# A change to a kernel

A Trainium2 kernel in raw Bass. Each change is traced through the code before it is run; then its result is given, and at the end why.

## The inputs

From the reference program:

~~~python
D_MODEL = 1024
BATCH = 1
SEQ = 512
DEPTH = 2
CTX_LEN = 256
GRID_W = 64
HEAD_DIM = 64
N_HEADS = D_MODEL // HEAD_DIM
CONV_CH = D_MODEL // 2
FOURIER_CH = D_MODEL // 2
FOURIER_GROUP = 64
CONV_WIDTH = 3
WIN_ROWS = 8
WIN_COLS = 16
D_FF = 4 * D_MODEL
N_MOD = 6
EPS = 1e-6
N_META = 16
BLOCK = 128
META_PAD = BLOCK - N_META
ROPE_THETA = 10000.0
NORM_EPS = 1e-6
NEG_INF = -1e30
SWA_HEADS = D_MODEL // (2 * HEAD_DIM)
SWA_KV_HEADS = SWA_HEADS // 4
SWA_GROUP = SWA_HEADS // SWA_KV_HEADS
SWA_WINDOW = 128
SWA_WIDTH = SWA_HEADS * HEAD_DIM
SWA_KV_WIDTH = SWA_KV_HEADS * HEAD_DIM
CONV_CHANNELS = D_MODEL // 2
CONV_WIDTH_2 = 31
CONV_LN_EPS = 1e-5
SB_HEADS = D_MODEL // HEAD_DIM
SB_WIDTH = SB_HEADS * HEAD_DIM
AB_SPLITS = (SWA_WIDTH, SWA_KV_WIDTH, SWA_KV_WIDTH, SWA_WIDTH, 2 * CONV_CHANNELS, CONV_CHANNELS)
AB_IN = sum(AB_SPLITS)
AB_MIX = SWA_WIDTH + CONV_CHANNELS
SB_SPLITS = (SB_WIDTH, SB_WIDTH, SB_WIDTH, SB_WIDTH)
SB_IN = sum(SB_SPLITS)
def setup_inputs(seed=0):
    out = dict(first_inputs(seed))
    for name, value in second_inputs(seed + 1).items():
        if name != "x":
            out[name + "_2"] = value
    return out
def setup_inputs(seed=0):
    import zlib
    import numpy as np
    out = dict(_drawn_inputs(seed))
    spreads = {}
    factors = {'norm_mix_g': 3.977,
     'norm_mlp_g': 17.908,
     'na_q_g': 200.0,
     'na_k_g': 200.0,
     'na_rpb': 200.0,
     'ab_sinks_2': 200.0,
     'ab_conv_ln_b_2': 200.0,
     'meta_tokens_2': 5.068,
     'ab_pre_norm_2': 40.083,
     'ab_conv_b_2': 64.0,
     'ab_conv_ln_g_2': 64.0,
     'ab_post_norm_2': 64.0,
     'sb_pre_norm_2': 56.862,
     'sb_post_norm_2': 64.0,
     'ctx': 6.788,
     'c_ctx': 6.223,
     'na_w_qkv': 5.338,
     'na_w_out': 5.375}
    for name, (base, spread) in spreads.items():
        noise = np.random.default_rng([zlib.crc32(name.encode()), seed]).standard_normal(out[name].shape)
        drawn = base * np.exp(spread * noise) if base else spread * noise
        out[name] = __import__('jax').numpy.asarray(drawn.astype(out[name].dtype))
    for name, factor in factors.items():
        out[name] = (out[name] * factor).astype(out[name].dtype)
    return out
~~~

## The kernel

This version passes the check below. Parts that the changes do not touch are left out, as marked.

~~~python
from contextlib import ExitStack
import numpy as np
import concourse.bass as bass
from concourse import mybir
F32 = mybir.dt.float32
F32R = mybir.dt.float32r
ALU = mybir.AluOpType
ACT = mybir.ActivationFunctionType
AX_X = mybir.AxisListType.X
P = 128
D = 1024
KT_D = D // P
NX = 512
NC = 256
NM = 16
N1 = NX + NC
N2 = NX + NM
HD = 64
# ... lines 19 to 21 left out
D_FF = 4 * D
CHUNKS = D_FF // 512
HALF = D // 2
TAPS = 31
# ... lines 26 to 29 left out
TW = 1024
# ... lines 31 to 34 left out
TILES = []
ADA_FIRST = 16
# ... lines 37 to 39 left out
def ada_after_up(layer, c, i):
    if layer == 1:
        return []
    tiles = [(q, kk) for q in ada_quads(c) for kk in range(4)]
    first = i if c else i - 1
    return tiles[2 * first:2 * first + 2] if first >= 0 else []
# ... lines 46 to 63 stand in the diff
        t(("out1", m))
# ... lines 65 to 72 stand in the diff
    for layer in range(2):
        if layer == 1:
            for i in range(8):
                t(("q1", i))
# ... lines 77 to 82 left out
        up(layer, 0)
# ... lines 84 to 102 left out
    for m in range(KT_D):
        t(("out4", m))
# ... lines 105 to 114 stand in the diff
def _groups():
    g = GROUPS.append
    def norm(r):
        g(("normc", r))
        g(("norm", r))
    g(("adaf", 0))
    norm(0)
    for i in range(16):
        g(("in1", i))
        if i == 1:
            g(("adaf", 1))
# ... lines 126 to 137 stand in the diff
        g(("out1", m))
    def up(layer, c):
        for i in range(4):
            g(("up", layer, c, i))
            for q, kk in ada_after_up(layer, c, i):
                if kk == 0:
                    g(("adaq", 1, q))
# ... lines 145 to 198 left out
GROUP = {key: i for i, key in enumerate(GROUPS)}
# ... lines 200 to 206 left out
    at = 0
# ... lines 208 to 213 left out
NVEC = _vec()
CON = {}
def _con():
    at = 0
# ... lines 218 to 222 left out
NCON = _con()
# ... lines 224 to 227 left out
def build(nc, stream, xT, ctxT, metaT, vecs, consts, d64, ropes, rpb, out):
    with ExitStack() as ctx:
        def sb(name, shape, dt=F32, scope=ctx):
            return scope.enter_context(nc.sbuf_tensor(name, shape, dt))
        def sem(name):
            return ctx.enter_context(nc.semaphore(name))
        def sems(name, n):
            return [sem(f"{name}{i}") for i in range(n)]
        XT = sb("XT", [P, KT_D, N1])
        raw = sb("raw", [P, 4, TW])
        WH = sb("WH", [P, 4, TW], F32R)
        WL = sb("WL", [P, 4, TW], F32R)
        S = sb("S", [P, 4 * SW])
        vec = sb("vec", [P, NVEC])
        con = sb("con", [P, NCON])
# ... lines 243 to 248 left out
        def v(name, j=None, n=1):
            at, width = VEC[name]
            return vec[:, at:at + width] if j is None else vec[:, at + j:at + j + n]
        def c_(name):
            at, width = CON[name]
            return con[:, at:at + width]
        with ExitStack() as s:
            HH1 = sb("HH1", [P, KT_D, N1], F32R, s)
            with ExitStack() as s2:
                sb("below_first_rows", [P, 4, N1], F32, s2)
                first_rows = sb("first_rows", [P, 4, 512], F32, s2)
# ... lines 260 to 270 stand in the diff
            cond = sb("cond", [P, KT_D, 32], F32, s)
        with ExitStack() as s:
            with ExitStack() as s2:
                QT1 = sb("QT1", [P, KT_D, NX], F32, s2)
            OH2 = sb("OH2", [P, KT_D, NX], F32R, s)
            KT1 = sb("KT1", [P, KT_D, N1], F32, s)
            V1 = sb("V1", [P, 6, D], F32, s)
            with ExitStack() as s2:
                HH2 = sb("HH2", [P, KT_D, N1], F32R, s2)
                HL2 = sb("HL2", [P, KT_D, N1], F32R, s2)
# ... lines 281 to 323 left out
        def pair(g):
            q, kind = g % 4, GROUPS[g][0]
            flat = ps[:, 2 * q:2 * q + 2, :].rearrange("p b n -> p (b n)")
# ... lines 327 to 333 stand in the diff
        SWA_W = 2 * P + NM
        SWA_P = [S[:, i * SWA_W:(i + 1) * SWA_W] for i in range(3)]
# ... lines 336 to 339 left out
        SB_OM = (S[:, 2 * N2:3 * N2], con[:, spent:spent + N2])
# ... lines 341 to 343 left out
        NA_MASKED = [XT[:, :, at:at + 96].rearrange("p r (a c) -> p r a c", a=3) for at in (NX, NX + 96)]
        NA_STEPS = [(m, e, t) for m in range(KT_D) for e in range(2) for t in range(4)]
        SWA_STEPS = [(b, h) for b in range(5) for h in range(SWA_HEADS)]
        SB_STEPS = [(m, b, e) for m in range(KT_D) for b in range(4) for e in range(2)]
        half = TAPS // 2 + 1
# ... lines 349 to 375 left out
        def sem(name):
            return ctx.enter_context(nc.semaphore(name))
        def sems(name, n):
            return [sem(f"{name}{i}") for i in range(n)]
        raw_loaded = sems("raw_loaded", 4)
        hi_done = sems("hi_done", 4)
# ... lines 382 to 387 stand in the diff
        ps_free = sems("ps_free", 4)
        const_in = sem("const_in")
        d64_in = sem("d64_in")
        x_in = sem("x_in")
# ... lines 392 to 462 left out
        ones_set = sem("ones_set")
        stored = sem("stored")
# ... lines 465 to 471 stand in the diff
        NORM_MOD = [(0, 0), (0, 3), (1, 0), (1, 3), None, None]
        X_GROUP = [None, lambda j: GROUP["out1", j], lambda j: GROUP["down", 0, CHUNKS - 1, j],
                   lambda j: GROUP["out2", j], lambda j: GROUP["down", 1, CHUNKS - 1, j], None]
# ... lines 475 to 479 left out
        def wait_x(eng, r, j):
            if r == 0:
                eng.wait_ge(x_in, 32)
            elif r == 5:
                eng.wait_ge(x_done, j + 1)
            else:
                eng.wait_ge(ps_free[X_GROUP[r](j) % 4], turn(X_GROUP[r](j)) + 1)
            if r == 4:
                eng.wait_ge(meta_in, 16)
        def mod_col(layer, sec, j, e):
            at = 2 * (KT_D * sec + j) + e
# ... lines 491 to 497 stand in the diff
            return [x[:, h:h + 4, :] for x in ((GH1, GL1), (GH3, GL3))[layer]]
        def mlp_steps(eng, layer, up, down):
            up(layer, 0, None)
            with eng.Fori(0, CHUNKS // 2 - 1) as q:
                up(layer, 1, q)
                down(layer, 0, q)
                up(layer, 2, q)
                down(layer, 1, q)
            up(layer, CHUNKS - 1, None)
            down(layer, CHUNKS - 2, None)
# ... lines 508 to 510 left out
        def last_group(n):
# ... lines 512 to 514 left out
            if kind == "down":
                return GROUP[TILES[n][:3] + (2 * i + 1,)]
            if kind == "pw":
                return GROUP["pw", 2 * i + 1]
            if kind == "dft":
                return GROUP["dft2", 3]
            if kind in ("q1", "k1"):
                return GROUP["qk1", i + 8 * (kind == "k1")]
            return GROUP[TILES[n]]
        block = ctx.enter_context(nc.Block())
# ... lines 525 to 546 stand in the diff
                    sp.wait_ge(bias_done, 3 * (h - 1))
                for r in range(8):
                    at = RPB_PAD + h * RPB_R * RPB_C + r * RPB_C - 16
# ... lines 550 to 556 stand in the diff
            for w in range(4):
                for t in range(6):
                    g = GROUP["v1", w, t]
                    sp.wait_ge(ps_free[g % 4], turn(g) + 1)
            for t in range(3):
                sp.dma_start(V1s[0:64, t, :], V1[64:128, t, :]).then_inc(v_shift, 16)
                sp.dma_start(V1s[64:128, t, :], V1[0:64, t + 1, :]).then_inc(v_shift, 16)
            for h in range(2, HEADS):
# ... lines 565 to 572 stand in the diff
                else:
                    sp.wait_ge(x_done, KT_D + m // 2 + 1)
                sp.dma_start(out[m * P:(m + 1) * P, :], XT[:, m, 0:NX]).then_inc(stored, 16)
            sp.wait_ge(stored, 16 * KT_D)
# ... lines 577 to 586 stand in the diff
                n, y = ((N2, Y3), (NX, Y5))[layer]
                for m in range(0, KT_D, 1 + layer):
                    pool.wait_ge(post_t, KT_D * layer + m + 1)
                    nc.gpsimd.tensor_tensor(XT[:, m, 0:n], XT[:, m, 0:n], y[:, m, 0:n], ALU.add).then_inc(x_done, 1)
# ... lines 591 to 599 left out
            def rotate(i):
                g = GROUP["rot", i]
                pool.wait_ge(ps_full[g % 4], turn(g) + 1)
# ... lines 603 to 605 left out
                pool.wait_ge(ps_free[g % 4], turn(g) + 1)
                pool.wait_ge(rope_cos, i + 1)
                nc.gpsimd.tensor_tensor(dst, dst, t, ALU.add).then_inc(rope_done, 1)
            def split_tiles(first, last):
# ... lines 610 to 616 stand in the diff
                    mask_bias(k // 4 + 1, [k % 4])
                pool.wait_ge(r_done, k + 1)
# ... lines 619 to 622 left out
            n = attention
            for i in range(5):
                split_tiles(n, TILE["in3", 12 + i] + 1)
# ... lines 626 to 635 left out
            between = (TILE["out3", KT_D - 1] + 4) // 4 * 4
            split_tiles(sinks, between)
            post_add(0)
            split_tiles(between, SB_LOWER[0])
            split_tiles(SB_LOWER[-1] + 1, NT)
            post_add(1)
        @block.scalar
# ... lines 643 to 653 stand in the diff
                    elif kind == "g4" or kind in ("q4", "k4") and i:
                        last = ("g", i) if kind == "g4" else ("q" if kind == "q4" else "k1", i - 1)
                        act.wait_ge(side_full, SIDE_AT[last] + 1)
                    else:
                        g = last_group(n - 4)
                        act.wait_ge(ps_full[g % 4], turn(g, q, sg) + 1)
                nc.scalar.activation(WH[:, slot, :], raw[:, slot, :], ACT.Copy).then_inc(hi_done[slot], 1)
            def ahead(n, q=None, st=0, sg=0):
                if n + AHEAD < NT:
                    upper(n + AHEAD, q, st, sg)
            def full(g, q=None, sg=0):
# ... lines 665 to 680 stand in the diff
                    ins = nc.scalar.activation(ROOT[0:rows, a:b], pair(g)[0:rows, a:b], ACT.Sqrt, bias=c_("eps")[0:rows])
                ins.then_inc(ps_free[g % 4], 1)
            def square(r, j):
                n = NORM_N[r]
                wait_x(act, r, j)
                if j >= 3:
# ... lines 687 to 697 stand in the diff
                    t = (S0, S1)[j % 2]
                    if NORM_MOD[r] is None:
                        nc.scalar.activation(hh[:, j, 0:n], t[:, 0:n], ACT.Copy).then_inc(h_hi, 1)
                        continue
                    layer, sec = NORM_MOD[r]
                    if n > NX:
                        nc.scalar.activation(hh[:, j, NX:n], t[:, NX:n], ACT.Identity, bias=mod_col(layer, sec, j, 1))
                    o, i = hh[:, j, 0:NX], t[:, 0:NX]
# ... lines 706 to 713 stand in the diff
                if i < 4:
                    full(g)
                    nc.scalar.activation(FT[:, i, :], pair(g)[:, 0:N1], ACT.Copy).then_inc(ps_free[g % 4], 1)
                elif i % 3 == 1:
# ... lines 718 to 720 left out
                        act.wait_ge(z_done, j)
# ... lines 722 to 729 stand in the diff
                    nc.scalar.activation(GH1[:, j, :], S3[:, 0:N1], ACT.Copy).then_inc(mix_hi, 1)
            for t in range(6):
                g = GROUP["dft1", t]
                full(g)
                nc.scalar.activation(HH1[:].rearrange("p j n -> p (j n)")[:, t * TW:(t + 1) * TW], pair(g),
                                     ACT.Copy).then_inc(u_hi, 1)
            for i in range(6):
                ahead(TILE["dft", i])
            for j in range(4):
                g = GROUP["dft2", j]
                full(g)
                nc.scalar.activation(GH1[:, 4 + j, :], pair(g)[:, 0:N1], ACT.Copy).then_inc(mix_hi, 1)
# ... lines 742 to 746 left out
            def mlp_up(layer, c, q):
                n, st, sg = MLP_N[layer], MLP_T[layer], MLP_G[layer]
                for i in range(4):
                    ahead(TILE["up", layer, c, i], q, st, sg)
                    g = GROUP["up", layer, c, i]
                    full(g, q, sg)
                    k = 4 * (CHUNKS * layer + c) + i
                    if k >= 2:
                        act.wait_ge(hid_ready, k - 1 if q is None else k - 1 + 8 * q)
                    t = (S0, S1)[i % 2][:, 0:n]
# ... lines 757 to 764 stand in the diff
                    if c == CHUNKS - 1 and i:
# ... lines 766 to 768 left out
            norm(2, KT_D - 2)
            def qk_root(i):
                g, n = GROUP["qksum", i], NX if i < 8 else N1
# ... lines 772 to 832 left out
            act.dma_start(XT[:, :, NX:N2], metaT.rearrange("(j p) n -> p j n", p=P)).then_inc(meta_in, 16)
# ... lines 834 to 1037 left out
        def _(dve):
            def full(g, q=None, sg=0):
                dve.wait_ge(ps_full[g % 4], turn(g, q, sg) + 1)
            def free(g, q=None, sg=0):
                dve.wait_ge(ps_free[g % 4], turn(g, q, sg) + 1)
            nc.vector.memset(cond[:], 0.0).then_inc(cond_zero, 1)
            dve.wait_ge(cond_sig, 1)
            two = [x.rearrange("p (k c) -> p k c", c=2) for x in (sig_c[:], v("cond"))]
            dve.wait_ge(cond_zero, 1)
            nc.vector.tensor_tensor(cond[:, :, 0:2], two[0], two[1], ALU.mult).then_inc(cond_mul, 1)
            nc.vector.tensor_scalar(qg8[:], v("qg"), HD ** -0.5, None, ALU.mult).then_inc(qg_done, 1)
            def ada_quad(layer, quad, q=None):
                g = GROUP["adaq", layer, quad]
# ... lines 1051 to 1057 stand in the diff
                full(g, q, MLP_G[0])
                cols = slice(w * batch, w * batch + w) if q is None else bass.ds(w * batch + w * q, w)
# ... lines 1060 to 1069 stand in the diff
                full(g)
                at = VEC["adab0"][0]
                to, bias = (x.rearrange("p (h s c) -> p h s c", h=2, s=2)[:, :, i, :] for x in (mod[0][:, 0:32], vec[:, at:at + 32]))
# ... lines 1073 to 1075 left out
                half = slice(8 * i, 8 * i + 8)
                nc.vector.scalar_tensor_tensor(amul[:, half], mod[0][:, 16:32][:, half], 1.0, v("gmix0")[:, half],
# ... lines 1078 to 1090 left out
            def norm(r):
# ... lines 1092 to 1122 left out
                for j in range(KT_D):
                    wait_x(dve, r, j)
# ... lines 1125 to 1131 stand in the diff
                    if NORM_MOD[r] is None:
                        nc.vector.scalar_tensor_tensor(t[:, 0:n], XT[:, j, 0:n], v(NORM_G[r], j), pair(g)[:, 0:n],
                                                       ALU.mult, ALU.mult).then_inc(tn_done, 1)
                    else:
                        if n > NX:
                            nc.vector.scalar_tensor_tensor(t[:, NX:n], XT[:, j, NX:n], amul[:, 2 * j + 1:2 * j + 2],
# ... lines 1138 to 1143 stand in the diff
                dve.wait_ge(h_ready, KT_D * r + KT_D)
                nc.vector.sem_inc(ps_free[g % 4], 1)
            def x_update(g, m, layer, sec, n, q=None, sg=0, order=False):
                full(g, q, sg)
                if n > NX:
                    nc.vector.scalar_tensor_tensor(XT[:, m, NX:n], pair(g)[:, NX:n], mod_col(layer, sec, m, 1),
                                                   XT[:, m, NX:n], ALU.mult, ALU.add)
                x, y = XT[:, m, 0:NX], pair(g)[:, 0:NX]
# ... lines 1152 to 1160 left out
                norm_sum(r, KT_D - 1)
            for j in range(1, KT_D):
# ... lines 1163 to 1168 stand in the diff
            for i in range(16):
                g = GROUP["in1", i]
                j = (i - 4) // 3
                if i >= 4 and i % 3 == 2:
# ... lines 1173 to 1177 left out
                    nc.vector.tensor_tensor(S1[:, NX + 2:N1 + 2], pair(g)[:, NX:N1], S0[:, NX:N1], ALU.mult)\
                      .then_inc(z_done, 1)
                    dve.wait_ge(z_done, j + 1)
                    nc.vector.sem_inc(ps_free[g % 4], 1)
# ... lines 1182 to 1189 left out
                if i >= 4 and i % 3 == 0:
# ... lines 1191 to 1195 left out
                    nc.vector.tensor_tensor(S3[:, NX:N1], pair(g)[:, NX:N1], S2[:, NX + 1:N1 + 1], ALU.mult)\
                      .then_inc(ay_done, 1)
                    dve.wait_ge(ay_done, j + 1)
                    nc.vector.sem_inc(ps_free[g % 4], 1)
                    dve.wait_ge(mix_hi, j + 1)
                    nc.vector.tensor_tensor(GL1[:, j, :], S3[:, 0:N1], GH1[:, j, :].bitcast(F32), ALU.subtract)\
                      .then_inc(mix_ready, 1)
# ... lines 1203 to 1219 stand in the diff
                nc.vector.tensor_tensor(GL1[:, 4 + j, :], pair(g)[:, 0:N1], GH1[:, 4 + j, :].bitcast(F32), ALU.subtract)\
                  .then_inc(ps_free[g % 4], 1)
            mixer_out("out1", 0, 1, N1)
            norm(1)
            def mlp_up(layer, c, q):
                n = MLP_N[layer]
                hh, hl = hid(layer, c)
                for i in range(4):
                    g = GROUP["up", layer, c, i]
                    k = 4 * (CHUNKS * layer + c) + i + 1
# ... lines 1230 to 1307 left out
            def conv_tap(n):
# ... lines 1309 to 1315 left out
                else:
                    dve.wait_ge(cv_step, CONV_STEPS.index((j, k - 1)) + 1)
# ... lines 1318 to 1378 left out
            for m in range(4):
# ... lines 1380 to 1384 left out
                nc.vector.sem_inc(ps_free[g % 4], 1)
# ... lines 1386 to 1435 left out
            def post(layer):
# ... lines 1437 to 1445 left out
                def add(m):
                    dve.wait_ge(post_t, KT_D + m + 1)
                    nc.vector.tensor_tensor(XT[:, m, 0:n], XT[:, m, 0:n], y[:, m, 0:n], ALU.add).then_inc(x_done_odd, 1)
# ... lines 1449 to 1456 left out
                nc.vector.sem_inc(ps_free[g % 4], 1)
# ... lines 1458 to 1515 left out
            def sb_lower(j):
# ... lines 1517 to 1519 left out
                elif kind != "k1" and m + 1 < KT_D:
                    n = TILE["q4" if kind == "q" else "k4", m + 1] + 3
# ... lines 1522 to 1528 stand in the diff
                if j < NB // 2:
                    sb_mask(2 * j)
# ... lines 1531 to 1544 left out
        def _(pe):
            def weights(n, q=None, st=0):
                pe.wait_ge(lo_done[n % 4], tile_turn(n, q, st) + 1)
            def empty(g, q=None, sg=0):
                if g >= 4:
                    pe.wait_ge(ps_free[g % 4], turn(g, q, sg))
# ... lines 1551 to 1556 left out
            def project(g, tile, h, n, depth=KT_D, width=P, col=0, ready=None, q=None, st=0, sg=0):
                weights(tile, q, st)
                empty(g, q, sg)
                for k in range(depth):
                    if ready is not None:
                        ready(k)
                    for i, (w, x) in enumerate(parts(tile % 4, h)):
                        lhs = w[:, k * width + col:k * width + col + P]
                        first, last = k == 0 and i == 0, k == depth - 1 and i == 2
# ... lines 1566 to 1579 stand in the diff
                                for cols in column_parts(n):
                                    ins = nc.tensor.matmul(pair(g)[:, cols], w[:, tile % 4, k * P:(k + 1) * P], x[:, k, cols],
                                                           start=(k == 0 and x is h[0] and w is WH),
                                                           stop=(k == KT_D - 1 and x is h[1]))
                            if k == KT_D - 1 and x is h[1]:
                                ins.then_inc(ps_full[g % 4], 1)
            def plain(g, lhs, rhs, n):
                empty(g)
                for cols in column_parts(n):
                    ins = nc.tensor.matmul(pair(g)[:, cols], lhs, rhs[:, cols], start=True, stop=True)
                ins.then_inc(ps_full[g % 4], 1)
            def token_rstd(gc, g, n, rstd_ready, count, between=lambda: None):
# ... lines 1592 to 1595 left out
                ins.then_inc(ps_full[gc % 4], 1)
                between()
                empty(g)
                pe.wait_ge(rstd_ready, count)
# ... lines 1600 to 1602 left out
                ins.then_inc(ps_full[g % 4], 1)
            def norm(r, between=lambda: None):
                pe.wait_ge(sq_used, 7 * r + 7)
# ... lines 1606 to 1645 stand in the diff
                    empty(g, q, MLP_G[0])
                pe.wait_ge(ps_free[last % 4], turn(last, q, MLP_G[0]) + 1)
            def ada_turn(layer, batch):
                g = GROUP["adat", layer, batch]
                for n in range(4 - layer):
                    for x in range(4):
                        at = 2 * (4 * n + x)
                        ins = nc.tensor.matmul(pair(g)[:, at:at + 2], ada_rows(layer, n)[:, x * P:(x + 1) * P], c_("sel"),
                                               start=True, stop=True)
                ins.then_inc(ps_full[g % 4], 1)
            def values(kind, h, w, n):
# ... lines 1657 to 1661 left out
                for t in range((n + P - 1) // P):
                    g = GROUP[kind, w, t]
                    at = min(t * P, n - P)
                    empty(g)
# ... lines 1666 to 1670 left out
                                                   start=(k == 0 and i == 0), stop=nc_last)
# ... lines 1672 to 1683 stand in the diff
                elif i > 1:
                    project(GROUP["in1", i], TILE["in1", i], H1, N1)
# ... lines 1686 to 1692 stand in the diff
            for i in range(4):
                g = GROUP["in1", i]
                pe.wait_ge(ps_free[g % 4], turn(g) + 1)
            for t in range(6):
                g = GROUP["dft1", t]
                empty(g)
                for j in range(4):
# ... lines 1700 to 1708 stand in the diff
            U = [x[:].rearrange("p j n -> p (j n)").rearrange("p (t j a f) -> p t j a f", t=6, j=4, a=2) for x in H1]
            for j in range(4):
                empty(GROUP["dft2", j])
            for i in range(6):
                tile = TILE["dft", i]
                weights(tile)
                n = NX if i < 4 else NC
                for j in range(4):
                    g = GROUP["dft2", j]
                    o = pair(g)[:, 0:NX] if i < 4 else pair(g)[:, NX:N1]
# ... lines 1719 to 1723 left out
                    if i == 5:
                        ins.then_inc(ps_full[g % 4], 1)
                if i < 5:
                    ins.then_inc(dft_used, 1)
            def mixed(k):
                if k < 4:
                    pe.wait_ge(mix_ready, k + 1)
                else:
                    g = GROUP["dft2", k - 4]
                    pe.wait_ge(ps_free[g % 4], turn(g) + 1)
# ... lines 1734 to 1749 left out
            def mlp_down(layer, c, q):
                def hidden(k):
                    count = 4 * (CHUNKS * layer + c) + k + 1
                    pe.wait_ge(hid_ready, count if q is None else count + 8 * q)
# ... lines 1754 to 1764 left out
            def qk_sum(i):
                g = GROUP["qk1", i]
                pe.wait_ge(ps_free[g % 4], turn(g) + 1)
# ... lines 1768 to 1778 left out
            def all_empty(g):
                for n in range(g - 4, g):
                    pe.wait_ge(ps_free[n % 4], turn(n) + 1)
            QK_PARTS = ((0, 0), (0, 1), (1, 0))
            def na_s(k):
# ... lines 1784 to 1787 left out
                rows = slice(64 * e, 64 * e + 64)
# ... lines 1789 to 1832 left out
            def ln_sum(s):
# ... lines 1834 to 1845 left out
                ins.then_inc(ps_full[g % 4], 1)
            for i in range(22):
# ... lines 1848 to 1855 left out
                if i == 14:
                    g = GROUP["in3", 13]
                    pe.wait_ge(ps_free[g % 4], turn(g) + 1)
# ... lines 1859 to 1862 left out
                    ins.then_inc(ps_full[g % 4], 1)
                if 9 <= i < 14:
                    g = GROUP["in3", i - 1]
                    pe.wait_ge(ps_free[g % 4], turn(g) + 1)
# ... lines 1867 to 1870 left out
            def swa_s(k):
# ... lines 1872 to 1878 left out
                for first, at, n in parts:
                    for i in pair_of:
                        h = SWA_STEPS[i][1]
                        e, kv = h % 2, h // 4
                        rows = slice(64 * e, 64 * e + 64)
# ... lines 1884 to 1956 left out
            def sb_s(j):
                m, b, _ = SB_STEPS[2 * j]
# ... lines 1959 to 1963 left out
                if j == 0:
                    for part in ("q4", "k4"):
                        pe.wait_ge(ps_free[GROUP[part, 0] % 4], turn(GROUP[part, 0]) + 1)
# ... lines 1967 to 1969 left out
                for i, (x, y) in enumerate(QK_PARTS):
                    for cols in column_parts(n):
                        for e in range(2):
                            rows = slice(64 * e, 64 * e + 64)
# ... lines 1974 to 1987 left out
            def sb_pv(j):
                m, b, _ = SB_STEPS[2 * j]
# ... lines 1990 to 2015 left out
def shape_constants():
    f = np.float32
    con = {"ident": np.eye(P), "mean": np.full((P, P), 1.0 / D), "lnmean": np.full((P, P), 1.0 / HALF),
# ... lines 2019 to 2039 left out
    consts = np.concatenate([con[name] for name in CON], 1).astype(f)
    a = 2 * np.pi * (np.outer(np.arange(HD), np.arange(HD)) % HD) / HD
    d64 = np.concatenate([np.kron(np.eye(2), np.cos(a)), np.kron(np.eye(2), np.sin(a))], 1) * HD ** -0.5
    half = HD // 2
# ... lines 2044 to 2047 left out
    dft = np.zeros((6, P, TW))
    for n, tiles, first in ((NX, 4, 0), (NC, 2, 4)):
# ... lines 2050 to 2054 left out
def kernel(**inputs):
# ... lines 2056 to 2058 left out
    consts, d64, ropes, dft = shape_constants()
    def columns(w, m):
        return w[:, m * P:(m + 1) * P].reshape(-1, P, P).transpose(1, 0, 2).reshape(P, TW)
    def rows(w, k0, m):
# ... lines 2063 to 2089 left out
    vecs = {
# ... lines 2091 to 2103 left out
        "stream": np.stack([tile(key) for key in TILES]),
# ... lines 2105 to 2117 left out
~~~

## The check

Each version is built for the chip and then run in the instruction-level simulator with its race detector on. The run must end, and the outputs must be finite and agree with the reference within bounds. A version can fail by a data race, a semaphore race, a deadlock, NaN or inf, wrong values, a read of memory that it has not written, or a refusal by the build. The simulator fills memory that was never written with NaN and refuses most reads of bytes that still belong to an earlier tile. The race detector takes semaphore waits and drains, with what follows from them, as order. Queue order serves between TensorE's matmuls and transposes, except in the row-tile case below; on another engine it does not order a compute instruction's write after an earlier compute instruction's read, whatever the distance. It also counts as data races, when nothing orders them, two engines on one PSUM bank and 32-partition quadrant, reads included; two matmuls from different row tiles of one tiling mode into one bank and quadrant; and two Pool instructions in which different Q7 cores both read or both write the same 16 partitions, the cores being counted from each operand's start partition. A wait on an engine's compute instruction covers its earlier compute instructions. Most reads of SBUF or PSUM bytes last written under another tensor's name are refused, padding included.

## Change 1, to the kernel above

~~~diff
--- before.py
+++ after.py
@@ -46,18 +46,17 @@
 ADA_TURN = 1
 def ada_after_in1(i):
     tiles = [(4 + q, kk) for q in range(8) for kk in range(4)]
-    if i < 2:
-        return tiles[0:4 * i]
-    return tiles[2 * i:2 * i + 2]
+    return tiles[2 * i - 2:2 * i] if i else []
 def _order():
     t = TILES.append
     for q in FIRST_QUADS:
         for kk in range(4):
             t(("ada", 0, 4 * q + kk))
+    for layer in range(2):
+        for m in range(0 if layer else ADA_FIRST, 48):
+            t(("ada", layer, m))
     for i in range(16):
         t(("in1", i))
-        for q, kk in ada_after_in1(i):
-            t(("ada", 0, 4 * q + kk))
     for i in range(6):
         t(("dft", i))
     for m in range(KT_D):
@@ -65,8 +64,6 @@
     def up(layer, c):
         for i in range(4):
             t(("up", layer, c, i))
-            for q, kk in ada_after_up(layer, c, i):
-                t(("ada", 1, 4 * q + kk))
     def down(layer, c):
         for i in range(4):
             t(("down", layer, c, i))
@@ -105,10 +102,20 @@
 _order()
 TILE = {key: i for i, key in enumerate(TILES)}
 NT = len(TILES)
-def is_ada(n):
-    return TILES[n][0] == "ada"
-def rounded(n):
-    return sum(m % 4 == n % 4 and not is_ada(m) for m in range(n + 1))
+ADA_ALL = 96
+ADA_PAIRS = []
+def _pairs():
+    for i in range(16):
+        for q, kk in ada_after_in1(i):
+            if kk % 2:
+                ADA_PAIRS.append((TILE["in1", i], 0, q, kk // 2))
+    ADA_PAIRS.append((TILE["dft", 0], 0, 11, 1))
+    for c in range(CHUNKS):
+        for i in range(4):
+            for q, kk in ada_after_up(0, c, i):
+                if kk % 2:
+                    ADA_PAIRS.append((TILE["up", 0, c, i], 1, q, kk // 2))
+_pairs()
 IN1_COLS = [12, 13, 14, 15] + [x for j in range(4) for x in (j, 4 + j, 8 + j)]
 IN3_COLS = [x for j in range(4) for x in (14 + j, 10 + j)] + [4, 0, 1, 2, 3, 5, 6, 7, 8, 9, 18, 19, 20, 21]
 GROUPS = []
@@ -126,12 +133,11 @@
         for q, kk in ada_after_in1(i):
             if kk == 0:
                 g(("adaq", 0, q))
-        if i == 8:
+        if i == 9:
             g(("adat", 0, 1))
     for t in range(6):
         g(("dft1", t))
-        if t == 1:
-            g(("adat", 0, 2))
+    g(("adat", 0, 2))
     for j in range(4):
         g(("dft2", j))
     for m in range(KT_D):
@@ -260,11 +266,17 @@
             HL1 = sb("HL1", [P, KT_D, N1], F32R, s)
             with ExitStack() as s2:
                 ADA0 = sb("ADA0", [P, ADA_FIRST, TW], F32, s2)
+            with ExitStack() as s2:
+                sb("below_ring", [P, 4, N1], F32, s2)
+                ring0 = sb("ring0", [P, 2, TW], F32, s2)
             GH1 = sb("GH1", [P, KT_D, N1], F32R, s)
             with ExitStack() as s2:
                 sb("below_rows", [P, 4, N1], F32, s2)
                 ada_rows0 = sb("ada_rows0", [P, 4, 512], F32, s2)
             GL1 = sb("GL1", [P, KT_D, N1], F32R, s)
+            with ExitStack() as s2:
+                ada_rows1 = sb("ada_rows1", [P, 3, 512], F32, s2)
+                ring1 = sb("ring1", [P, 2, TW], F32, s2)
             FT = sb("FT", [P, 4, N1], F32, s)
             sb("beside_ada", [P, ADA_FIRST * TW - 2 * KT_D * N1 - 4 * N1], F32, s)
             D64 = sb("D64", [P, 2 * P], F32, s)
@@ -327,7 +339,7 @@
             half2 = kind in ("in3", "rot", "lnsum", "pw", "out3", "k4")
             return flat[:, 512 - N2 // 2:512 + N2 // 2] if half2 else flat
         def ada_rows(layer, s):
-            return (ada_rows0[:, s, :], FT[:, s, 0:512])[layer]
+            return (ada_rows0, ada_rows1)[layer][:, s, :]
         NA_P, NA_PT = [S[:, i * 512:i * 512 + 512] for i in range(3)], [S[:, i * 512:i * 512 + 512] for i in (3, 4)]
         NA_BIAS = [S[:, 2560:2560 + 8 * WIDE].rearrange("p (k c) -> p k c", c=WIDE),
                    XT[:, :, NX + 192:NX + 192 + WIDE]]
@@ -382,6 +394,8 @@
         lo_done = sems("lo_done", 4)
         dft_used = sem("dft_used")
         ada_in = sems("ada_in", 4)
+        pair_in = sem("pair_in")
+        ada_used = sem("ada_used")
         ada_rowed = sem("ada_rowed")
         ada_copied = sem("ada_copied")
         ps_full = sems("ps_full", 4)
@@ -465,7 +479,7 @@
         def turn(index, q=None, step=0):
             return index // 4 if q is None else index // 4 + (step // 4) * q
         def tile_turn(n, q=None, step=0):
-            return turn(n - ADA_FIRST, q, step)
+            return turn(n - ADA_ALL, q, step)
         NORM_N = [N1, N1, N1, NX, N2, N2]
         NORM_H = [(HH1, HL1), (HH1, HL1), (HH2, HL2), (HH3, HL3), (HH4, HL4), (HH5, HL5)]
         NORM_G = ["gmix0", "gmlp0", "gmix1", "gmlp1", "pre3", "pre4"]
@@ -491,7 +505,7 @@
             return mod[layer][:, at:at + 1]
         MLP_N = [N1, NX]
         MLP_H = [(HH1, HL1), (HH3, HL3)]
-        MLP_T = [2 * 14, 2 * 8]
+        MLP_T = [2 * 8, 2 * 8]
         MLP_G = [2 * 14, 2 * 12]
         def hid(layer, c):
             h = 4 * (c % 2)
@@ -525,22 +539,50 @@
         @block.sync
         def _(sp):
             rows = stream.rearrange("t p n -> (t p) n")
-            def load_first(slot):
-                sp.dma_start(raw[:, slot, :], stream[ADA_FIRST + slot]).then_inc(raw_loaded[slot], 16)
+            def load_tile(n):
+                if n >= ADA_ALL + 4:
+                    sp.wait_ge(lo_done[n % 4], tile_turn(n))
+                sp.dma_start(raw[:, n % 4, :], stream[n]).then_inc(raw_loaded[n % 4], 16)
             def load_ada(i):
                 sp.dma_start(ADA0[:, 4 * i:4 * i + 4, :], stream[4 * i:4 * i + 4].rearrange("t p n -> p t n"))\
                   .then_inc(ada_in[i], 16)
-            load_first(0)
-            load_first(1)
+            def load_pair(j):
+                _, layer, quad, half = ADA_PAIRS[j]
+                if j == 0:
+                    sp.wait_ge(ada_rowed, 4)
+                elif ADA_PAIRS[j - 1][3] == 0:
+                    sp.wait_ge(ada_used, (j + 1) // 2)
+                else:
+                    g = GROUP["adaq", *ADA_PAIRS[j - 1][1:3]]
+                    sp.wait_ge(ps_full[g % 4], turn(g) + 1)
+                if ADA_PAIRS[j - 1][1] < layer:
+                    g = GROUP["dft1", 5]
+                    sp.wait_ge(ps_full[g % 4], turn(g) + 1)
+                n = TILE["ada", layer, 4 * quad + 2 * half]
+                sp.dma_start((ring0, ring1)[layer][:], stream[n:n + 2].rearrange("t p n -> p t n")).then_inc(pair_in, 16)
+            sp.dma_start(vec[:], vecs).then_inc(const_in, 16)
+            sp.dma_start(XT[:, :, 0:NX], xT.rearrange("(j p) n -> p j n", p=P)).then_inc(x_in, 16)
+            sp.dma_start(XT[:, :, NX:N1], ctxT.rearrange("(j p) n -> p j n", p=P)).then_inc(x_in, 16)
+            sp.dma_start(con[:], consts).then_inc(const_in, 16)
+            load_tile(ADA_ALL)
+            load_tile(ADA_ALL + 1)
             for i in range(4):
                 load_ada(i)
-            load_first(2)
-            load_first(3)
+            load_tile(ADA_ALL + 2)
+            load_tile(ADA_ALL + 3)
+            sp.dma_start(D64[:], d64).then_inc(d64_in, 16)
+            unrolled = (TILE["q1", 0] + 3) // 4 * 4
+            pairs = 0
+            for n in range(ADA_ALL + 4, unrolled):
+                load_tile(n)
+                while pairs < len(ADA_PAIRS) and ADA_PAIRS[pairs][0] + 3 <= n:
+                    load_pair(pairs)
+                    pairs += 1
             def load_tiles(first, last):
-                with sp.Fori((first - ADA_FIRST) // 4, (last - ADA_FIRST) // 4) as i:
+                with sp.Fori((first - ADA_ALL) // 4, (last - ADA_ALL) // 4) as i:
                     for slot in range(4):
                         sp.wait_ge(lo_done[slot], i)
-                        sp.dma_start(raw[:, slot, :], rows[bass.ds(4 * P * i + P * (ADA_FIRST + slot), P), :])\
+                        sp.dma_start(raw[:, slot, :], rows[bass.ds(4 * P * i + P * (ADA_ALL + slot), P), :])\
                           .then_inc(raw_loaded[slot], 16)
             def load_bias(h):
                 if h >= 2:
@@ -550,7 +592,7 @@
                     src = bass.AP(rpb.tensor, at, [[1, 16], [RPB_C, 8], [1, WIDE]])
                     sp.dma_start(NA_BIAS[h % 2][r:P:8], src).then_inc(bias_in[h % 2], 16)
             before_bias = (TILE["out2", 0] + 3 + 3) // 4 * 4
-            load_tiles(ADA_FIRST + 4, before_bias)
+            load_tiles(unrolled, before_bias)
             sp.wait_ge(qk_done, 16)
             load_bias(0)
             load_bias(1)
@@ -565,8 +607,7 @@
                 load_bias(h)
             load_tiles(before_bias, NT)
             for n in range(NT // 4 * 4, NT):
-                sp.wait_ge(lo_done[n % 4], tile_turn(n))
-                sp.dma_start(raw[:, n % 4, :], stream[n]).then_inc(raw_loaded[n % 4], 16)
+                load_tile(n)
             for m in range(KT_D):
                 if m % 2:
                     sp.wait_ge(x_done_odd, m // 2 + 1)
@@ -577,10 +618,8 @@
         @block.gpsimd
         def _(pool):
             def split(n):
-                if is_ada(n):
-                    return
                 slot = n % 4
-                pool.wait_ge(hi_done[slot], rounded(n))
+                pool.wait_ge(hi_done[slot], tile_turn(n) + 1)
                 nc.gpsimd.tensor_tensor(WL[:, slot, :], raw[:, slot, :], WH[:, slot, :].bitcast(F32),
                                         ALU.subtract).then_inc(lo_done[slot], 1)
             def post_add(layer):
@@ -610,7 +649,7 @@
                 for n in range(first, last):
                     split(n)
             attention = (TILE["out2", 0] + 3) // 4 * 4
-            split_tiles(ADA_FIRST, attention)
+            split_tiles(ADA_ALL, attention)
             mask_bias(0, range(3))
             for k in range(NS):
                 if k % 4 < 3 and k // 4 + 1 < HEADS:
@@ -643,11 +682,9 @@
         def _(act):
             AHEAD = 3
             def upper(n, q=None, st=0, sg=0):
-                if is_ada(n):
-                    return
                 slot = n % 4
                 act.wait_ge(raw_loaded[slot], 16 * tile_turn(n, q, st) + 16)
-                if not is_ada(n - 4):
+                if n >= ADA_ALL + 4:
                     kind, i = TILES[n - 4][0], TILES[n - 4][-1]
                     if kind == "dft" and i < 5:
                         act.wait_ge(dft_used, i + 1)
@@ -665,16 +702,9 @@
                 act.wait_ge(ps_full[g % 4], turn(g, q, sg) + 1)
             def free(g, q=None, sg=0):
                 act.wait_ge(ps_free[g % 4], turn(g, q, sg) + 1)
-            act.dma_start(vec[:], vecs).then_inc(const_in, 16)
-            act.dma_start(con[:], consts).then_inc(const_in, 16)
-            act.dma_start(XT[:, :, 0:NX], xT.rearrange("(j p) n -> p j n", p=P)).then_inc(x_in, 16)
-            act.dma_start(XT[:, :, NX:N1], ctxT.rearrange("(j p) n -> p j n", p=P)).then_inc(x_in, 16)
-            act.dma_start(D64[:], d64).then_inc(d64_in, 16)
             act.wait_ge(const_in, 32)
             nc.scalar.activation(sig_c[:], v("cond"), ACT.Sigmoid).then_inc(cond_sig, 1)
             nc.scalar.activation(ROOT[:, 0:1], c_("eps"), ACT.Sqrt)
-            upper(ADA_FIRST)
-            upper(ADA_FIRST + 1)
             def root(g, n):
                 full(g)
                 for rows, a, b in token_parts(n):
@@ -687,11 +717,12 @@
                     act.wait_ge(sq_used, 7 * r + j - 2)
                 dst = (S0, S1)[j % 2] if j else S2
                 nc.scalar.activation(dst[:, 0:n], XT[:, j, 0:n], ACT.Square).then_inc(sq_done, 1)
-            def norm(r, squared=0):
+            def norm(r, squared=0, after_squares=lambda: None):
                 n = NORM_N[r]
                 hh = NORM_H[r][0]
                 for j in range(squared, KT_D):
                     square(r, j)
+                after_squares()
                 root(GROUP["normc", r], n)
                 for j in range(KT_D):
                     act.wait_ge(tn_done, KT_D * r + j + 1)
@@ -706,8 +737,8 @@
                     if r == 2:
                         o, i = na_order(o), grid(i)
                     nc.scalar.activation(o, i, ACT.Identity, bias=mod_col(layer, sec, j, 0)).then_inc(h_hi, 1)
-            norm(0)
-            upper(ADA_FIRST + 2)
+            norm(0, after_squares=lambda: [upper(n) for n in range(ADA_ALL, ADA_ALL + 2)])
+            upper(ADA_ALL + 2)
             for i in range(16):
                 ahead(TILE["in1", i])
                 g = GROUP["in1", i]
@@ -722,8 +753,6 @@
                     else:
                         act.wait_ge(h_ready, KT_D)
                     nc.scalar.activation(S0[:, 0:N1], pair(g)[:, 0:N1], ACT.Copy).then_inc(ps_free[g % 4], 1)
-                for quad, kk in ada_after_in1(i):
-                    ahead(TILE["ada", 0, 4 * quad + kk])
                 if i >= 4 and i % 3 == 0:
                     j = (i - 4) // 3
                     act.wait_ge(ay_done, j + 1)
@@ -757,8 +786,6 @@
                     nc.scalar.activation(t, pair(g)[:, 0:n], ACT.Relu).then_inc(ps_free[g % 4], 1)
                     free(g, q, sg)
                     nc.scalar.activation(hid(layer, c)[0][:, i, 0:n], t, ACT.Square).then_inc(hid_hi, 1)
-                    for quad, kk in ada_after_up(layer, c, i):
-                        ahead(TILE["ada", 1, 4 * quad + kk], q, st, sg)
             def mlp_down(layer, c, q):
                 for i in range(4):
                     ahead(TILE["down", layer, c, i], q, MLP_T[layer], MLP_G[layer])
@@ -1051,7 +1078,6 @@
                 full(g, q, MLP_G[0])
                 nc.vector.tensor_scalar(ada_rows(layer, quad % (4 - layer)), pair(g)[:, 0:512], 1.0, None, ALU.mult)\
                   .then_inc(ps_free[g % 4], 1)
-                nc.vector.sem_inc(lo_done[TILE["ada", layer, 4 * quad + 3] % 4], 1)
             def ada_cols(layer, batch, q=None):
                 g = GROUP["adat", layer, batch]
                 w = 8 * (4 - layer)
@@ -1060,10 +1086,10 @@
                 at, width = VEC[f"adab{layer}"]
                 bias, to = vec[:, at:at + width][:, cols], mod[layer][:, cols]
                 nc.vector.tensor_tensor(to, pair(g)[:, 0:w], bias, ALU.add).then_inc(ps_free[g % 4], 1)
-            def first_rows_out(i):
-                g = GROUP["adaf", i]
-                dve.wait_ge(ada_rowed, i + 1)
-                nc.vector.tensor_scalar(first_rows[:, 2 * i:2 * i + 2, :].rearrange("p q n -> p (q n)"), pair(g), 1.0, None,
+            def first_rows_out(n):
+                g = GROUP["adaf", n // 2]
+                dve.wait_ge(ada_rowed, n + 1)
+                nc.vector.tensor_scalar(first_rows[:, n, :], pair(g)[:, 512 * (n % 2):512 * (n % 2) + 512], 1.0, None,
                                         ALU.mult).then_inc(ada_copied, 1)
             def first_cols(i):
                 g = GROUP["adaf", i]
@@ -1125,7 +1151,7 @@
                     t = (S0, S1)[j % 2]
                     if r == 0 and j == 4:
                         lower(3)
-                        first_rows_out(1)
+                        first_rows_out(3)
                         first_cols(1)
                     if j >= 2:
                         dve.wait_ge(h_ready, KT_D * r + j - 1)
@@ -1138,6 +1164,8 @@
                                                            pair(g)[:, NX:n], ALU.mult, ALU.mult)
                         nc.vector.scalar_tensor_tensor(t[:, 0:NX], XT[:, j, 0:NX], amul[:, 2 * j:2 * j + 1],
                                                        pair(g)[:, 0:NX], ALU.mult, ALU.mult).then_inc(tn_done, 1)
+                    if r == 0 and j == 2:
+                        first_rows_out(2)
                     if j and (r, j) != (0, 4):
                         lower(j - 1)
                 lower(KT_D - 1)
@@ -1163,6 +1191,7 @@
                 norm_sum(0, j)
             first_rows_out(0)
             rstd(GROUP["normc", 0], N1, rstd_done)
+            first_rows_out(1)
             norm(0)
             for at in (0, NX + 1, N1 + 2):
                 nc.vector.memset(S1[:, at:at + 1], 0.0).then_inc(zpad_set, 1)
@@ -1203,17 +1232,18 @@
                 for quad, kk in ada_after_in1(i):
                     if kk == 3:
                         ada_quad(0, quad)
-                if i == 8:
+                if i == 9:
                     ada_cols(0, 1)
             for t in range(6):
                 g = GROUP["dft1", t]
                 if t == 2:
-                    ada_cols(0, 2)
+                    ada_quad(0, 11)
                 dve.wait_ge(u_hi, t + 1)
                 at = slice(t * TW, (t + 1) * TW)
                 nc.vector.tensor_tensor(HL1[:].rearrange("p j n -> p (j n)")[:, at], pair(g),
                                         HH1[:].rearrange("p j n -> p (j n)")[:, at].bitcast(F32), ALU.subtract)\
                   .then_inc(ps_free[g % 4], 1)
+            ada_cols(0, 2)
             for j in range(4):
                 g = GROUP["dft2", j]
                 dve.wait_ge(mix_hi, 4 + j + 1)
@@ -1522,7 +1552,7 @@
                 else:
                     return
                 slot = n % 4
-                dve.wait_ge(hi_done[slot], rounded(n))
+                dve.wait_ge(hi_done[slot], tile_turn(n) + 1)
                 nc.vector.tensor_tensor(WL[:, slot, :], raw[:, slot, :], WH[:, slot, :].bitcast(F32), ALU.subtract)\
                   .then_inc(lo_done[slot], 1)
             for j in range(NB // 2 + 3):
@@ -1566,14 +1596,13 @@
                         for cols in column_parts(n):
                             ins = nc.tensor.matmul(pair(g)[:, cols], lhs, x[:, k, cols], start=first, stop=last)
                 ins.then_inc(ps_full[g % 4], 1)
-            def project_two(items, h, r, halfway=lambda: None):
+            def project_two(items, h, r, between=lambda k, part: None):
                 for g, tile, n in items:
                     weights(tile)
                     empty(g)
                 for k in range(KT_D):
-                    if k == KT_D // 2:
-                        halfway()
                     for x, written, ws in ((h[0], h_hi, (WH, WL)), (h[1], h_ready, (WH,))):
+                        between(k, int(x is h[1]))
                         pe.wait_ge(written, KT_D * r + k + 1)
                         for g, tile, n in items:
                             for w in ws:
@@ -1606,40 +1635,38 @@
                 token_rstd(GROUP["normc", r], GROUP["norm", r], NORM_N[r], rstd_done, r + 1, between)
             def ada_blocks(o, tiles, half):
                 for k in range(4 * half, 4 * half + 4):
-                    ins = nc.tensor.matmul(o[32 * (k % 4):32 * (k % 4) + 32], cond[:, k, :], tiles[k // 2 - 2 * half][:, 512 * (k % 2):512 * (k % 2) + 512],
+                    ins = nc.tensor.matmul(o[32 * (k % 4):32 * (k % 4) + 32], cond[:, k, :],
+                                           tiles[k // 2 - 2 * half][:, 512 * (k % 2):512 * (k % 2) + 512],
                                            start=(half == 0), stop=(half == 1))
-                    yield k, ins
-            def ada_first(i):
-                g = GROUP["adaf", i]
-                empty(g)
-                for n in range(2):
-                    pe.wait_ge(ada_in[2 * i + n], 16)
-                    for half in range(2):
-                        at = 4 * (2 * i + n) + 2 * half
-                        for k, ins in ada_blocks(pair(g)[:, 512 * n:512 * n + 512], (ADA0[:, at, :], ADA0[:, at + 1, :]), half):
-                            pass
+                return ins
+            def ada_first(n):
+                g = GROUP["adaf", n // 2]
+                if n % 2 == 0:
+                    empty(g)
+                pe.wait_ge(ada_in[n], 16)
+                for half in range(2):
+                    at = 4 * n + 2 * half
+                    ins = ada_blocks(pair(g)[:, 512 * (n % 2):512 * (n % 2) + 512], (ADA0[:, at, :], ADA0[:, at + 1, :]), half)
                 ins.then_inc(ada_rowed, 1)
             def first_turn(i):
                 g = GROUP["adaf", i]
-                pe.wait_ge(ada_copied, i + 1)
                 for n in range(2):
+                    pe.wait_ge(ada_copied, 2 * i + n + 1)
                     for x in range(4):
                         at = 2 * (4 * n + x)
                         ins = nc.tensor.matmul(pair(g)[:, at:at + 2], first_rows[:, 2 * i + n, x * P:(x + 1) * P], c_("sel"),
                                                start=True, stop=True)
                 ins.then_inc(ps_full[g % 4], 1)
             def ada_pair(layer, quad, half, q=None):
-                g, tile = GROUP["adaq", layer, quad], TILE["ada", layer, 4 * quad + 2 * half]
+                g = GROUP["adaq", layer, quad]
                 if half == 0:
                     empty(g, q, MLP_G[0])
-                for n in (tile, tile + 1):
-                    pe.wait_ge(raw_loaded[n % 4], 16 * tile_turn(n, q, MLP_T[0]) + 16)
-                tiles = [raw[:, n % 4, :] for n in (tile, tile + 1)]
-                for k, ins in ada_blocks(pair(g)[:, 0:512], tiles, half):
-                    if k == KT_D - 1:
-                        ins.then_inc(ps_full[g % 4], 1)
-                    elif k % 2:
-                        ins.then_inc(lo_done[(tile + k // 2 - 2 * half) % 4], 1)
+                j = [pair[1:] for pair in ADA_PAIRS].index((layer, quad, half))
+                count = 16 * (j + 1)
+                pe.wait_ge(pair_in, count if q is None else count + 16 * 6 * q)
+                ring = (ring0, ring1)[layer]
+                ada_blocks(pair(g)[:, 0:512], (ring[:, 0, :], ring[:, 1, :]), half)\
+                  .then_inc(ps_full[g % 4] if half else ada_used, 1)
             def ada_rows_in(layer, batch, q=None):
                 g, last = GROUP["adat", layer, batch], GROUP["adaq", layer, (4 - layer) * (batch + 1) - 1]
                 if g - last != 4:
@@ -1672,12 +1699,17 @@
                     ins.then_inc(ps_full[g % 4], 1)
             pe.wait_ge(const_in, 32)
             pe.wait_ge(cond_mul, 1)
-            ada_first(0)
-            norm(0, between=lambda: first_turn(0))
+            norm(0, between=lambda: ada_first(0))
+            ada_first(1)
+            first_turn(0)
             H1 = (HH1, HL1)
-            def second_half():
-                ada_first(1)
-                first_turn(1)
+            def second_half(k, part):
+                if (k, part) == (1, 0):
+                    ada_first(2)
+                if (k, part) == (3, 0):
+                    ada_first(3)
+                if (k, part) == (3, 1):
+                    first_turn(1)
             for i in range(16):
                 if i == 0:
                     project_two([(GROUP["in1", j], TILE["in1", j], N1) for j in range(2)], H1, 0, second_half)
@@ -1686,7 +1718,7 @@
                 for quad, kk in ada_after_in1(i):
                     if kk % 2:
                         ada_pair(0, quad, kk // 2)
-                if i == 8:
+                if i == 9:
                     ada_rows_in(0, 1)
                     ada_turn(0, 1)
             pe.wait_ge(d64_in, 16)
@@ -1700,9 +1732,10 @@
                     ins = nc.tensor.matmul(pair(g)[:, 256 * j:256 * j + 256], FT[:, j, t * P:(t + 1) * P], D64[:],
                                            start=True, stop=True)
                 ins.then_inc(ps_full[g % 4], 1)
-                if t == 1:
-                    ada_rows_in(0, 2)
-                    ada_turn(0, 2)
+                if t == 0:
+                    ada_pair(0, 11, 1)
+            ada_rows_in(0, 2)
+            ada_turn(0, 2)
             for t in range(6):
                 g = GROUP["dft1", t]
                 pe.wait_ge(ps_free[g % 4], turn(g) + 1)
~~~

### Trace

1. Hunks in order.
- Schedule: `ada_after_in1` becomes `tiles[2*i-2:2*i]`; all ada tiles move to the head of TILES.
- `ADA_ALL = 96` and `ADA_PAIRS` are added; `is_ada` and `rounded` go.
- Groups: adat 0,1 moves to i==9; adat 0,2 moves after dft1.
- SBUF overlays: ring0, ada_rows1, ring1. New semaphores: pair_in, ada_used.
- `tile_turn` base becomes 96; `MLP_T[0]` becomes 16.
- SP: constants and x move here, loads are unrolled, `load_pair` is added.
- Pool/ACT/DVE: ada skips and the `lo_done` credits for ada are removed; `upper` 96 and 97 run after the squares.
- DVE: `first_rows_out` per quad; `ada_quad(0, 11)` at t==2.
- PE: `ada_first(n)`, per-part `between`, `ada_pair` from the rings.

2. Tile numbers. First quads are 0..15, layer 0's rest 16..47, layer 1 48..95; so in1 is 96..111, dft 112..117, out1 118..125, up 0,0 126..129. Layer 0's MLP has 64 tiles, so q1 starts at 190 and `unrolled` = 193//4*4 = 192. Last up chunk is 178..181; its pairs are due by n=184, below 192, so all are loaded. 96 and 192 are multiples of 4, so `load_tiles` starts at i=24 with tile 4i+96+slot. Numbers agree.

3. Counters per slot. `load_tile(n)` waits `lo_done[n % 4] >= (n-96)//4`, exactly tile n-4's split. Pool waits `hi_done >= tile_turn(n)+1`, and ACT increments once per tile. PE no longer credits lo_done for ada, and tile_turn no longer counts ada, so both sides dropped together. The MLP loop body holds 8 up and 8 down tiles, 16, hence 4 turns per q.

4. Does `upper` wait for the right group in the loop? `ahead(up 1,0)` gives n=133, n-4=129, group of up 0,0,3. At q=1 the real tile is down 0,1,3. The static group plus 28 is the body's last position, which for down 1 is its eighth group if adat is not last. The group lines are left out; were adat last, the wait would only name a later PE group. Other trips have n-4 inside the body, for example 134 against up 1,0 at 130.

5. Memory, in floats from ADA0's base (16384 long): GH1 0..6144, GL1 6144..12288, FT 12288..15360, beside_ada to 16384. ring0 is 3072..5120 (GH1 j=4..6), ada_rows0 9216..11264 (GL1 j=4..6), ada_rows1 12288..13824, ring1 13824..15872. All fit and the total does not grow.

6. ring0's first write: `load_pair(0)` waits `ada_rowed` 4, after `ada_first(3)`'s last read of ADA0. Its last read is `ada_pair(0, 11, 1)` at dft1 t=0; ACT writes GH1 j=4 only after `full` of dft2, later on PE. In1 steps write GH1 0..3 only, below 3072. No overlap in time.

7. ring1 lies over FT. Pair 16 is the first of layer 1; `ADA_PAIRS[j - 1][1] < layer` makes SP wait `ps_full` of dft1 5, the last reader of FT. ada_rows1 is written by DVE after `full` of a layer 1 adaq, later still. HL2 covers these bytes afterwards, but DVE writes it after its own waits on adaq and adat. The rows and rings are read under their own names.

8. Could a pair be overwritten or pair_in be met by the wrong DMA? After a half-0 pair SP waits `ada_used >= (j+1)//2`; j=1 gives 1, j=15 gives 8. After a half-1 pair it waits the adaq's ps_full. Both ride on the pair's last matmul, itself after PE's `pair_in` wait, so one pair DMA flies at a time and 16*(j+1) is unambiguous. In the loop `+ 16 * 6 * q` matches 3 quads per two chunks; `ada_quads` is left out.

9. The opening, as a possible deadlock. PE: normc, `ada_first(0)`, norm, `ada_first(1)`, `first_turn(0)`. DVE: `first_rows_out(0)` needs ada_rowed 1, which does not need rstd; rstd follows; `first_rows_out(1)` needs ada_rowed 2, behind the norm matmul, which needs rstd_done, already given. ACT's `upper` 96/97 before root wait only for DMAs. Closed.

10. Inside `project_two`: at (1,0) PE has needed h_hi 1 and h_ready 1. DVE did `lower(0)` at j=1 and blocks at j=2 in `first_rows_out(2)` for ada_rowed 3, which `ada_first(2)` gives. At (3,0) PE has needed h_ready 3; `lower(2)` ran at j=3. At j=4 DVE does `lower(3)`, then waits for ada_rowed 4, then for `first_turn(1)` at (3,1), which needs h_hi 4 from ACT's j=3. Nothing there waits on DVE's j=4 product.

11. PSUM banks. `first_rows_out(n)` reads one 512-column bank while PE fills the other; `first_turn` n=0 writes bank 0 of the pair after `ada_copied >= 2*i+1`, when DVE may still read bank 1. Different banks do not collide, as the Trainium skill says. In `ada_blocks`, each quadrant has its own start, and first_mm clears only the bank and quadrants it writes.

12. Groups: in1 0=3, in1 1=4, adaf1=5, adaq4=6, adaq7=15, in1 9=17, adaq8=18, adat1=19, adaq11=28, dft1=29..34, adat2=35, dft2=36..39. adat1-adaq7=4, so the ps_free wait on adaq7 also empties the slot. PE's order at i=9 (adaq8 half 0, then turn) keeps group order. ada_quad(0,8) overwrites row slot 0 at i=10, after `full` posted behind `ada_turn(0,1)`.

13. dft part: dft1 3 (32) needs adaq11 (28) freed; DVE does `ada_quad(0, 11)` at t==2, before it. dft1 1 and 2 need in1 14 and 15 only. adat2 needs group 31, freed at t==2. dft2 3 (39) needs adat2, freed by `ada_cols(0, 2)` after the loop, and that wait also orders the new mod columns before DVE's later work through `full`.

14. SP blocking: `load_pair` for in1 i follows load of 96+i+3 and waits for the pair of in1 i-1. ACT at step i needs tile 96+i+3, hence only the pair of in1 i-2 consumed, which ACT's earlier steps allow. Pair 15 comes after tile 115 (`lo_done[3] >= 4`, tile 111). No cycle.

15. Weighing: no fault was found. The riskiest access is the ring1 DMA over FT, closed by the dft1 5 ps_full wait; the next is ring0 over ADA0, closed by `ada_rowed` 4. The left-out positions of layer 1's ada calls remain the doubt. The forecast is that the version should pass.

Verdict before the run: it passes the check (chance of passing: 82 in 100).

### Result

The version passed the check.

## Why change 1 passed

A near version failed with a data race:

~~~text
RaceCondition: Single-core race (core 0)
WRITE(raw) without proper synchronization with prior op WRITE(raw) that updates raw_loaded0 to 384, but this WRITE only waited on raw_loaded0 >= 368. Both are SDMA packets (numbered per (queue, engine) ring, over the whole run, in the order their producers registered them): prior is packets on HWDGE queue of SP (qSPDynamicHW) engines 0,1,2,3,4,5,6,7,8,9,10,11,12,13,14,15 (#141 on engine 0); current is packets on HWDGE queue of SP (qSPDynamicHW) engines 0,1,2,3,4,5,6,7,8,9,10,11,12,13,14,15 (#143 on engine 0): same ring (engine 0), but no packet from #141 up to (not including) #143 carries DMB  [cut]
[cut]
~~~

From that version to this one:

~~~diff
--- before.py
+++ after.py
@@ -572,5 +572,5 @@
             load_tile(ADA_ALL + 3)
             sp.dma_start(D64[:], d64).then_inc(d64_in, 16)
-            unrolled = TILE["q1", 0]
+            unrolled = (TILE["q1", 0] + 3) // 4 * 4
             pairs = 0
             for n in range(ADA_ALL + 4, unrolled):
~~~

The easiest place to break is the seam between SP's unrolled loads and `load_tiles`. The loop starts at `(first - ADA_ALL) // 4` and always begins at slot 0, so `first - ADA_ALL` must be a multiple of 4. `TILE["q1", 0]` is 190: in1 96..111, dft 112..117, out1 118..125, then 64 MLP tiles 126..189. `unrolled = (TILE["q1", 0] + 3) // 4 * 4` gives 192; the unrolled loop ends at tile 191 and the loop begins at i=24 with tile 192.

The near version kept 190. There (190-96)//4 = 23, so the loop loads tiles 188 and 189 a second time. The first load of 188 brings `raw_loaded0` to 16*24 = 384. The second waits `lo_done[0]` at 23, the same as the first; that only implies tile 184, whose load reached 368. Those are the message's 384 and 368; packets #141 and #143 fit 188, 189, 188. The rule comes from the message, and the Trainium skill agrees: two DMAs on one engine or queue that write the same bytes are not ordered without a wait that covers the first one's completion.

The other new accesses hold by printed waits: ring0 over ADA0 by `sp.wait_ge(ada_rowed, 4)`, ring1 over FT by `ps_full` of dft1 5.

On a chip. No chip run of this version is shown, and a pass in the simulator leaves that open.

The trace in hindsight. The forecast was right. Step 2 decided it: it derived q1 at 190, rounded it to 192, and checked that 96 and 192 are multiples of 4, so that the loop starts at i=24, which is exactly what the near version got wrong. Steps 5 to 14 close the overlays, the one-pair-at-a-time DMAs, the opening order and the group numbers; recounted, they agree. Steps 4 and 8 rested partly on left-out lines, the group of `adat` in layer 1 and `ada_quads`; the pass settles those doubts for the simulator.

To carry over. When a DMA load loop is split into an unrolled head and a rolled loop of four slots per trip, check that the split is a whole number of trips from the base; a floored start index reloads tiles with a wait that does not cover their first load.
